# A change to a kernel

A Trainium2 kernel in raw Bass. Each change is traced through the code before it is run; then its result is given, and at the end why.

## The inputs

From the reference program:

~~~python
D_MODEL = 2048
BATCH = 1
SEQ = 256
DEPTH = 1
CHUNK = 64
EPS = 1e-6
A_HEADS = 8
A_DK = 128
A_DV = 128
A_CONV = 4
A_QK = A_HEADS * A_DK
A_V = A_HEADS * A_DV
B_HEADS = 4
B_DK = 128
B_DV = 256
B_GATE_RANK = 16
B_GATE_NORM = 16.0
B_QK = B_HEADS * B_DK
B_V = B_HEADS * B_DV
N_GROUPS = 4
EXP_PER_GROUP = 8
N_EXPERTS = N_GROUPS * EXP_PER_GROUP
TOPK_IN_GROUP = 2
D_FF_EXPERT = 512
ROW_BLOCK = 128
IN_SPLITS = (A_QK, A_QK, A_V, A_V, A_HEADS, A_HEADS,
             B_QK, B_QK, B_V, B_V, B_GATE_RANK, D_MODEL, D_MODEL)
IN_COLS = 2 * A_QK + 2 * A_V + 2 * A_HEADS + 2 * B_QK + 2 * B_V + B_GATE_RANK + 2 * D_MODEL
kernel_name = "hybrid_gdn_gla_hiermoe_block"
_drawn_inputs = setup_inputs
def setup_inputs(seed: int = 0) -> dict:
    key = jax.random.key(seed)
    ks = jax.random.split(key, 24)
    L, D = DEPTH, D_MODEL
    nrm = jax.random.normal
    dt = jnp.exp(jax.random.uniform(ks[4], (L, A_HEADS)) * (jnp.log(0.1) - jnp.log(0.001)) + jnp.log(0.001))
    return {
        "x": nrm(ks[0], (BATCH, SEQ, D), jnp.float32),
        "norm_mix": 1.0 + 0.01 * nrm(ks[1], (L, D)),
        "w_in": nrm(ks[2], (L, D, IN_COLS)) * D ** -0.5,
        "conv_a": nrm(ks[3], (L, A_CONV, 2 * A_QK + A_V)) * A_CONV ** -0.5,
        "a_log": jnp.log(jax.random.uniform(ks[5], (L, A_HEADS), minval=1.0, maxval=16.0)),
        "dt_bias": dt + jnp.log(-jnp.expm1(-dt)),
        "a_norm": 1.0 + 0.01 * nrm(ks[6], (L, A_DV)),
        "w_gk2": nrm(ks[7], (L, B_GATE_RANK, B_QK)) * B_GATE_RANK ** -0.5,
        "b_gk": 0.1 * nrm(ks[8], (L, B_QK)),
        "b_norm": 1.0 + 0.01 * nrm(ks[9], (L, B_DV)),
        "w_oa": nrm(ks[10], (L, A_V, D)) * A_V ** -0.5,
        "w_ob": nrm(ks[11], (L, B_V, D)) * B_V ** -0.5,
        "w_out": nrm(ks[12], (L, D, D)) * D ** -0.5,
        "norm_ffn": 1.0 + 0.01 * nrm(ks[13], (L, D)),
        "w_rg": nrm(ks[14], (L, D, N_GROUPS)) * D ** -0.5,
        "b_rg": 0.01 * nrm(ks[15], (L, N_GROUPS)),
        "w_re": nrm(ks[16], (L, D, N_GROUPS, EXP_PER_GROUP)) * D ** -0.5,
        "b_re": 0.01 * nrm(ks[17], (L, N_GROUPS, EXP_PER_GROUP)),
        "w1": nrm(ks[18], (L, N_EXPERTS, D, D_FF_EXPERT)) * D ** -0.5,
        "w3": nrm(ks[19], (L, N_EXPERTS, D, D_FF_EXPERT)) * D ** -0.5,
        "w2": nrm(ks[20], (L, N_EXPERTS, D_FF_EXPERT, D)) * D_FF_EXPERT ** -0.5,
        "norm_final": 1.0 + 0.01 * nrm(ks[21], (D,)),
    }
def setup_inputs(seed=0):
    import zlib
    import numpy as np
    out = dict(_drawn_inputs(seed))
    spreads = {}
    factors = {'norm_mix': 3.005,
     'a_norm': 8.0,
     'b_norm': 4.419,
     'norm_ffn': 3.853,
     'b_rg': 64.0,
     'b_re': 39.336,
     'norm_final': 30.522}
    for name, (base, spread) in spreads.items():
        noise = np.random.default_rng([zlib.crc32(name.encode()), seed]).standard_normal(out[name].shape)
        drawn = base * np.exp(spread * noise) if base else spread * noise
        out[name] = __import__('jax').numpy.asarray(drawn.astype(out[name].dtype))
    for name, factor in factors.items():
        out[name] = (out[name] * factor).astype(out[name].dtype)
    return out
~~~

## The kernel

This version passes the check below. Parts that the changes do not touch are left out, as marked.

~~~python
from contextlib import ExitStack
import concourse.bass as bass
from concourse import mybir
F32 = mybir.dt.float32
F32R = mybir.dt.float32r
I32 = mybir.dt.int32
ALU = mybir.AluOpType
ACT = mybir.ActivationFunctionType
AX = mybir.AxisListType
P = 128
D = 2048
SEQ = 256
NM = SEQ // P
KT = D // P
CB = 512
# ... lines 16 to 26 left out
GH = 4
NG = A_HEADS // GH
GU = GH * NM
# ... lines 30 to 42 left out
LEVELS = [1 << i for i in range(7)]
# ... lines 44 to 59 left out
    which, i, _ = BLOCKS[b]
# ... lines 61 to 84 left out
] + [
    {f"{k}.0": v for k, v in
     {"gcb": 9, "ssq": 2, "vtok": 1, "khT": 1, "PT": 1, "dU2": 1, "dU4": 1, "dU8": 1, "dU16": 1, "dU32": 1,
      "dU64": 1, "Y1": 1, "o": 3}.items()},
    {f"{k}.1": v for k, v in
     {"gcb": 8, "ssq": 1, "vtok": 1, "khT": 1, "PT": 0, "dU2": 1, "dU4": 1, "dU8": 1, "dU16": 1, "dU32": 1,
      "dU64": 1, "Y1": 1, "o": 2}.items()},
# ... lines 92 to 104 left out
def build(nc, x, norm_mix, w_in, conv_a, a_log, dt_bias, a_norm, w_gk2, b_gk, b_norm, w_oa, w_ob, w_out,
# ... lines 106 to 116 left out
    with ExitStack() as ctx:
        semaphores = {}
        def sem(name):
            if name not in semaphores:
                semaphores[name] = ctx.enter_context(nc.semaphore(name))
            return semaphores[name]
        FREE = 53200
        ARENA = nc.sbuf_base + (-nc.sbuf_base) % 32
        arena = ctx.enter_context(nc.sbuf_tensor("arena", [P, FREE], F32))
        rounds_i = ctx.enter_context(nc.sbuf_tensor("rounds_i", [P, 2], I32))
        def cut(at, size):
            return arena[:, at:at + size], at + size
# ... lines 129 to 136 left out
        oaT_f, at = cut(OAB, A_HEADS * SEQ)
        obT_f, at = cut(at, A_HEADS * SEQ)
# ... lines 139 to 143 left out
        ringA, at = cut(RA, RING_A * CHUNK)
# ... lines 145 to 156 left out
        x1 = arena[:, OAB:OAB + NM * D].rearrange("p (m d) -> p m d", m=NM)
        at = consts
        ident, at = cut(at, P)
# ... lines 160 to 165 stand in the diff
            mask[b], at = cut(at, P)
        wsm, at = cut(at, KT * (GROUPS + NE))
        cw, at = cut(at, 3 * A_HEADS * TAPS)
        zs, at = cut(at, NM * NSM)
        nmix, at = cut(at, KT)
        nffn, at = cut(at, KT)
        anorm, at = cut(at, 1)
        bnorm, at = cut(at, 2)
        bgk, at = cut(at, B_HEADS)
        alog, at = cut(at, A_HEADS)
        dtb, at = cut(at, A_HEADS)
        half16 = NM * A_HEADS
        beta, at = cut(at, half16)
        gdec, at = cut(at, half16)
        xa, at = cut(at, half16)
        na, at = cut(at, half16)
        gcol, at = cut(at, half16)
        gdif, at = cut(at, half16)
        eg, at = cut(at, half16)
        ekd, at = cut(at, half16)
        bhalf, at = cut(at, half16)
        beg, at = cut(at, half16)
        ss1, at = cut(at, NM)
        rstd, at = cut(at, NM)
        rstdh, at = cut(at, NM)
        ssqk, at = cut(at, 16)
        rqk, at = cut(at, 16)
        rms, at = cut(at, 16)
        rmf, at = cut(at, 16)
        pw, at = cut(at, 16)
        ss2, at = cut(at, NM)
        rstd2, at = cut(at, NM)
        nfft, at = cut(at, KT)
        ssp, at = cut(at, NM * NC)
        bias, at = cut(at, GROUPS + NE)
        rbc, at = cut(at, SEQ)
        rbcq, at = cut(at, SEQ)
        rdiag, at = cut(at, NM * P)
# ... lines 204 to 208 left out
        at = RM
        Z1_AT = at
        Z1, at = cut(at, 6 * NM * CB)
# ... lines 212 to 222 left out
        temps(TEMPS, [("bqT", 1024), ("bkT", 1024), ("bT", 1024), ("bE", 1024), ("attn", 1024), ("btmp", 1024),
                      ("bS", 1024), ("bo", 2048), ("bth", 2048), ("wgk2", 512),
                      ("blrT", 256)])
        names["kdT"], names["kdtok"] = names["btmp"][:, 0:512], names["btmp"][:, 512:1024]
        temps(TEMPS, [("zT0", 1024), ("zT1", 1024), ("zT2", 1024), ("kbg", 1024), ("kdec", 512), ("nwT", 512),
                      ("aS", 512), ("gB", 1024), ("Dm", 1024), ("DT", 1024), ("L1", 1024), ("U", 1024), ("T", 1024),
                      ("Y", 1024)])
        names["inter"] = names["nwT"]
        convw = arena[0:TAPS, TEMPS:TEMPS + 3 * AQ]
        T_ = names
# ... lines 233 to 241 left out
        at = RM + EARLY_SLOTS * MS
# ... lines 243 to 246 left out
        sqs, at = cut(at, CB)
# ... lines 248 to 250 left out
        at = SPLIT0
        xeT, at = cut(at, KT * P)
# ... lines 253 to 258 left out
        aT, at = cut(at, FT * P)
        hid, at = cut(at, FF)
# ... lines 261 to 264 left out
        sel, at = cut(at, NM * P)
        pos, at = cut(at, NM * NE)
        Wt, at = cut(at, NM * NE)
        Mt, at = cut(at, NM * NE)
        assert at <= consts, (at, consts)
        selg, at = cut(RM + (EARLY_SLOTS + 2) * MS, NM * P)
# ... lines 271 to 273 left out
        at = MASKS
# ... lines 275 to 282 left out
        assert at <= MASKS + len(LEVELS) * P, at
# ... lines 284 to 293 left out
        def pair(step):
            return psum[:, (4 + 2 * (STEPS.index(step) % 2)) * CB:(4 + 2 * (STEPS.index(step) % 2)) * CB + 2 * CB]
        def drained(step):
            base, _, g = step.partition(".")
            g = int(g or 0)
            if base[0] == "Y" and base != "Y1":
                return "Y", 2 * (g * 6 + LEVELS.index(int(base[1:])))
            if base in ("Y1",) or base[:2] == "dU":
                return "U", g * 7 + (1 if base == "Y1" else LEVELS.index(int(base[2:])) + 1)
            if base[:2] == "Tt":
                return "T", g * 6 + LEVELS.index(int(base[2:]))
            if base[:2] == "lv":
                return "attn_tmp", (1 if base == "lv_eye" else LEVELS.index(int(base[2:])) + 2)
# ... lines 307 to 311 left out
            i = STEPS.index(step)
            return f"pair{i % 2}_full", i // 2 + 1
        def wait(eng, what):
# ... lines 315 to 322 stand in the diff
        CH_MIX = BCH * len(BLOCKS)
        MERGE, at_chunk = [], CH_MIX
        for c in list(range(PRE, NC)) + list(range(PRE)):
# ... lines 326 to 355 left out
        @block.sync
        def _(sp):
# ... lines 358 to 392 left out
            def load_pair(pair, n, u, lo, hi, first=False):
                for j in range(lo, hi):
                    part, e = divmod(j, 2)
# ... lines 396 to 455 left out
        @block.gpsimd
        def _(pool):
            links = [0]
            def link(ins):
                links[0] += 1
                ins.then_inc(sem("pool_link"), 1)
                pool.wait_ge(sem("pool_link"), links[0])
            nc.gpsimd.memset(ident, 0.0)
# ... lines 464 to 466 left out
            nc.gpsimd.affine_select(out=ident, in_=ident, compare_op=ALU.not_equal, fill=1.0, base=0,
                                    pattern=[[-1, P]], channel_multiplier=1).then_inc(sem("ident"), 1)
            link(nc.gpsimd.affine_select(out=upT, in_=upT, compare_op=ALU.is_ge, fill=0.0, base=0,
                                         pattern=[[1, P]], channel_multiplier=-1))
            def masks(upper):
                for b in LEVELS:
                    i = nc.gpsimd.memset(mask[b], 1.0)
                link(i)
                for part in range(2):
                    for b in LEVELS:
                        mb = P // (2 * b)
                        if upper:
                            base, st = ((-1000, [[-2 * b, mb], [1000, 2], [0, b]]) if part == 0
                                        else (b - 1, [[2 * b, mb], [0, 2], [0, b]]))
                        else:
                            base, st = ((-b, [[-2 * b, mb], [-1000, 2], [0, b]]) if part == 0
                                        else (2 * b - 1, [[2 * b, mb], [0, 2], [0, b]]))
                        v = mask[b].rearrange("p (m s r) -> p m s r", s=2, r=b)
# ... lines 485 to 490 stand in the diff
            def small(dst, src, name):
                pool.dma_start(dst, src, allow_slow_non_contiguous=True).then_inc(sem(name), 16)
            w3d = wsm[:, 0:KT * NSM].rearrange("p (k c) -> p k c", k=KT)
# ... lines 494 to 506 left out
            link(nc.gpsimd.tensor_scalar(ss1, ss1, 1.0 / D, EPS, ALU.mult, ALU.add))
            link(nc.gpsimd.tensor_tensor(rstd, ss1, pw[:, 0:NM], ALU.pow))
            nc.gpsimd.tensor_scalar(rstdh, rstd, 0.5, None, ALU.mult).then_inc(sem("rstd"), 1)
# ... lines 510 to 515 stand in the diff
                wait(pool, ("expD", g + 1))
                bv = mh(beta)[:, :, g * GH:(g + 1) * GH].rearrange("p n h -> p h n").unsqueeze(3)\
                    .to_broadcast([P, GH, NM, P])
                nc.gpsimd.tensor_tensor(T_["Dm"].rearrange("p (h n t) -> p h n t", h=GH, n=NM),
# ... lines 520 to 528 stand in the diff
                    .then_inc(sem("DTm"), 1)
                wait(pool, ("ssqk", g + 1))
                nc.gpsimd.tensor_tensor(rqk, ssqk, pw, ALU.pow).then_inc(sem("rqk"), 1)
                wait(pool, ("ktok", g + 1))
                k4 = T_["zT0"][:, 0:1024].rearrange("p (h n t) -> p h n t", h=GH, n=NM)
                nc.gpsimd.tensor_tensor(T_["kbg"].rearrange("p (h n t) -> p h n t", h=GH, n=NM), k4,
                                        mh(beg)[:, :, g * GH:(g + 1) * GH].rearrange("p n h -> p h n")
                                        .unsqueeze(3).to_broadcast([P, GH, NM, P]), ALU.mult)
                nc.gpsimd.tensor_tensor(units(T_["kdec"], GH), k4[:, :, 0, :],
                                        mh(ekd)[:, 0, g * GH:(g + 1) * GH].unsqueeze(2).to_broadcast([P, GH, P]),
                                        ALU.mult).then_inc(sem("k_scaled"), 1)
                wait(pool, ("A", g + 1))
                for i, b in list(enumerate(LEVELS))[1:-1]:
                    if i >= 2:
                        wait(pool, full(f"Y{LEVELS[i - 2]}.{g}"))
# ... lines 544 to 552 stand in the diff
                link(nc.gpsimd.tensor_tensor(rms[:, 0:8], rms[:, 0:8], rqk[:, 0:8], ALU.mult))
                link(nc.gpsimd.tensor_scalar(rms[:, 0:8], rms[:, 0:8], 1.0 / A_D, EPS, ALU.mult, ALU.add))
                link(nc.gpsimd.tensor_tensor(rmf[:, 0:8], rms[:, 0:8], pw[:, 0:8], ALU.pow))
                nc.gpsimd.tensor_tensor(rmf[:, 0:8], rmf[:, 0:8], rqk[:, 0:8], ALU.mult).then_inc(sem("a_rf"), 1)
# ... lines 557 to 562 left out
            nc.gpsimd.tensor_tensor(wr, wr, nfft.unsqueeze(2).to_broadcast([P, KT, GROUPS + NE]), ALU.mult)\
# ... lines 564 to 571 left out
            io = iota.unsqueeze(1).to_broadcast([P, 2, CAP])
            def select(n, p):
                pool.wait_ge(sem("gath"), n * 4 + 4)
                pool.wait_ge(sem("combT"), n + 1)
                for m in range(NM):
                    nc.gpsimd.tensor_tensor(
                        s4[:, m], io, pos[:, bass.ds(m * NE + 2 * p, 2)].unsqueeze(2).to_broadcast([P, 2, CAP]),
                        ALU.subtract)
# ... lines 580 to 582 left out
                for m in range(NM):
                    i = nc.gpsimd.tensor_tensor(
                        g4[:, m], s4[:, m],
                        Wt[:, bass.ds(m * NE + 2 * p, 2)].unsqueeze(2).to_broadcast([P, 2, CAP]), ALU.mult)
                i.then_inc(sem("selg"), 1)
                for m in range(NM):
                    col = pos[:, bass.ds(m * NE + 2 * p, 2)]
                    nc.gpsimd.tensor_tensor(col, col, iota[:, CAP - 1:CAP].to_broadcast([P, 2]), ALU.subtract)
# ... lines 591 to 597 left out
            for k in range(2):
                cs = slice(k * CB, (k + 1) * CB)
# ... lines 600 to 607 left out
        @block.scalar
        def _(act):
# ... lines 610 to 614 left out
            def evac(b):
# ... lines 616 to 623 left out
                dst = zsl(which, i)
# ... lines 625 to 641 left out
            wait(act, ("ident", 1))
# ... lines 643 to 694 left out
            for i, b in enumerate(LEVELS):
                if i == 0:
                    sp_.before("lv_eye")
# ... lines 698 to 701 left out
                if i:
                    sp_.before(f"lv{LEVELS[i - 1]}")
# ... lines 704 to 718 left out
            nc.scalar.activation(T_["bqT"], T_["bo"][:, 0:1024], ACT.Square)
            nc.scalar.activation(T_["bkT"], T_["bo"][:, 1024:2048], ACT.Square).then_inc(sem("b_sq"), 1)
            for g in range(NG):
# ... lines 722 to 743 left out
                nc.scalar.activation(T_["Dm"], T_["Dm"], ACT.Exp, scale=-1.0).then_inc(sem("expD"), 1)
# ... lines 745 to 748 left out
                    nc.scalar.activation(T_[f"zT{i}"][:, 0:1024], c[i], ACT.Square).then_inc(sem("sq"), 1)
                result("khT" + s)
                nc.scalar.activation(T_["zT1"][:, 0:1024], pair("khT" + s), ACT.Copy).then_inc(sem("khT"), 1)
# ... lines 752 to 758 stand in the diff
                    wait(act, full(f"Y{b}" + s))
                    nc.scalar.activation(T_["Y"][0:rows, n:2 * n], pair(f"Y{b}" + s)[0:rows, 512:512 + n], ACT.Copy)\
                        .then_inc(sem("Y"), 1)
                    sp_.before(f"Y{b}" + s)
                    sp_.rest()
                result("u0" + s)
                nc.scalar.activation(T_["T"][:, 0:512], pair("u0" + s)[:, 0:512], ACT.Copy).then_inc(sem("u0"), 1)
# ... lines 766 to 771 left out
                nc.scalar.activation(T_["T"][:, 512:1024], pair("v1" + s)[:, 0:512], ACT.Copy).then_inc(sem("v1"), 1)
# ... lines 773 to 775 left out
                nc.scalar.activation(T_["zT1"][:, 0:1024], T_["Y"], ACT.Square).then_inc(sem("a_sq"), 1)
# ... lines 777 to 889 left out
        def _(dve):
            links = [0]
            def link(ins):
                links[0] += 1
                ins.then_inc(sem("dve_link"), 1)
                dve.wait_ge(sem("dve_link"), links[0])
            tt = nc.vector.tensor_tensor
            ts = nc.vector.tensor_scalar
            stt = nc.vector.scalar_tensor_tensor
# ... lines 899 to 914 left out
            tt(w_lo[0][:, 0:2 * CB], ringA[:, 0, 0:2 * CB], w_hi[0][:, 0:2 * CB].bitcast(F32), ALU.subtract)\
# ... lines 916 to 918 left out
            tt(w_lo[0][:, 2 * CB:], ringA[:, 0, 2 * CB:], w_hi[0][:, 2 * CB:].bitcast(F32), ALU.subtract)\
                .then_inc(sem("w_lo"), 1)
            def evac(b):
# ... lines 922 to 927 left out
                dst, scale = zsl(which, i), rbc
                if which == "gla":
                    dve.wait_ge(sem("rbc"), 1)
                    wait(dve, full("cw"))
                    dst, scale = (T_["bqT"], rbcq) if i == 0 else (T_["bkT"], rbc)
                banks = psum[:, 2 * (b % 2) * CB:(2 * (b % 2) + 2) * CB]
                tt(dst.rearrange("p (h t) -> p h t", h=GH), banks.rearrange("p (h t) -> p h t", h=GH),
                   scale.unsqueeze(1).to_broadcast([P, GH, SEQ]), ALU.mult).then_inc(sem("zT"), 1)
# ... lines 936 to 944 left out
            tt(small_w[1], wsm[:, 0:KT * NSM], small_w[0].bitcast(F32), ALU.subtract).then_inc(sem("small_split"), 1)
            wait(dve, ("ident", 1))
            wait(dve, ("rstd", 1))
            for m in range(NM):
                i = ts(rdiag[:, m * P:(m + 1) * P], ident, rstd[:, m:m + 1], None, ALU.mult)
# ... lines 950 to 958 left out
            link(tt(mh(xa), zs3[:, :, A_HEADS:2 * A_HEADS], dtb.unsqueeze(1).to_broadcast([P, NM, A_HEADS]), ALU.add))
            stt(na, xa, -1.0, xa, ALU.mult, ALU.min).then_inc(sem("gate_cols"), 1)
# ... lines 961 to 965 left out
            link(stt(xa, xa, 0.0, na, ALU.max, ALU.add))
            link(tt(mh(xa), mh(xa), alog.unsqueeze(1).to_broadcast([P, NM, A_HEADS]), ALU.mult))
# ... lines 968 to 970 left out
            tt(gdif, pair("gc")[:, half16:2 * half16], gcol, ALU.subtract).then_inc(sem("gate_cols"), 1)
# ... lines 972 to 976 left out
            tt(b4, pair("gkT").rearrange("p (h t) -> p h t", h=B_HEADS),
               bgk.unsqueeze(2).to_broadcast([P, B_HEADS, SEQ]), ALU.add).then_inc(sem("gkx"), 1)
            dve.wait_ge(sem("gkx"), 1)
            stt(T_["bE"], T_["bT"], -1.0, T_["bT"], ALU.mult, ALU.min).then_inc(sem("gkn"), 1)
            sp_.rest()
            wait(dve, ("softplus_b", 2))
            link(stt(T_["bE"], T_["bT"], 0.0, T_["bE"], ALU.min, ALU.subtract))
            for u in range(GU):
                sl = slice(u * P, (u + 1) * P)
# ... lines 986 to 1009 stand in the diff
                def halves(t):
                    v = t.rearrange("p (m s r) -> p m s r", s=2, r=b)
                    return v[:, :, 0, :], v[:, :, 1, :]
                (blo, bup), (elo, eup) = halves(T_["bT"]), halves(T_["bE"])
                ref = blo[:, :, b - 1:b].to_broadcast([P, nb, b])
                if i:
                    dve.wait_ge(sem("qkm"), i)
                tt(elo, ref, blo, ALU.subtract)
                tt(eup, bup, ref, ALU.subtract).then_inc(sem("bdist"), 1)
                dve.wait_ge(sem("bE"), i + 1)
                if i:
                    result(f"lv{LEVELS[i - 1]}")
                tt(halves(km)[0], halves(T_["bkT"])[0], elo, ALU.mult)
                tt(halves(qm)[1], halves(T_["bqT"])[1], eup, ALU.mult).then_inc(sem("qkm"), 1)
# ... lines 1024 to 1026 left out
            add_level(len(LEVELS) - 1)
            bu = T_["bT"].rearrange("p (h n t) -> p h n t", h=B_HEADS, n=NM)
            eu = T_["bE"].rearrange("p (h n t) -> p h n t", h=B_HEADS, n=NM)
            dve.wait_ge(sem("qkm"), len(LEVELS))
            nc.vector.tensor_copy(eu[:, :, 1, :], bu[:, :, 1, :])
            tt(eu[:, :, 0, :], bu[:, :, 0, P - 1:P].to_broadcast([P, B_HEADS, P]), bu[:, :, 0, :], ALU.subtract)\
                .then_inc(sem("edges"), 1)
            dve.wait_ge(sem("bE"), 8)
            tt(units(T_["kdT"], B_HEADS), T_["bkT"].rearrange("p (h n t) -> p h n t", h=B_HEADS, n=NM)[:, :, 0, :],
               eu[:, :, 0, :], ALU.mult)
            result("lv64")
            q4 = qm.rearrange("p (h n t) -> p h n t", h=B_HEADS, n=NM)
            tt(q4[:, :, 1, :], T_["bqT"].rearrange("p (h n t) -> p h n t", h=B_HEADS, n=NM)[:, :, 1, :],
# ... lines 1040 to 1043 left out
            link(stt(T_["bth"], T_["bth"], 1.0, bg, ALU.add, ALU.mult))
            sp_.before("bo1")
            dve.wait_ge(sem("b_sq"), 1)
            nc.vector.reduce_sum(rms[:, 0:4], T_["bqT"].rearrange("p (h e) -> p h e", h=B_HEADS), axis=AX.X)
            link(nc.vector.reduce_sum(rms[:, 4:8], T_["bkT"].rearrange("p (h e) -> p h e", h=B_HEADS), axis=AX.X))
# ... lines 1049 to 1051 left out
            link(tt(o3, o3, rmf[:, 0:8].unsqueeze(2).to_broadcast([P, 8, B_DV]), ALU.mult))
# ... lines 1053 to 1058 left out
            for i in range(2):
# ... lines 1060 to 1063 left out
                for hf in range(2):
                    src = pair(f"obT{i}").rearrange("p (h f t) -> p h f t", h=2, f=2)[:, :, hf, :]
                    dst = obT[:, 4 * i:4 * i + 4, :].rearrange("p (h f) t -> p h f t", f=2)[:, :, hf, :]
                    j = ts(dst, src, bnorm[:, hf:hf + 1], 0.5, ALU.mult, ALU.mult)
                j.then_inc(sem("obT"), 1)
            for g in range(NG):
# ... lines 1070 to 1072 left out
                hs_g = slice(g * GH, (g + 1) * GH)
                def per_unit(t):
                    return mh(t)[:, :, hs_g].rearrange("p n h -> p h n").unsqueeze(3).to_broadcast([P, GH, NM, P])
# ... lines 1076 to 1078 left out
                for what, op, dst in (("Dn", ALU.max, "Dm"), ("DTn", ALU.min, "DT")):
                    link(tt(u4(T_[dst]), u4(pair("gcb" + s)), per_unit(gcol), ALU.subtract))
                    i = ts(T_[dst], T_[dst], 0.0, None, op)
# ... lines 1082 to 1084 left out
                for w in range(3):
# ... lines 1086 to 1088 left out
                    for back in range(1, TAPS):
                        if back < 3:
                            sp_.before("ssq" + s, most=1)
                        for h in range(GH):
                            wk = cwv[:, w, g * GH + h, TAPS - 1 - back:TAPS - back]
                            i = stt(c4[:, h, back:], z4[:, h, 0:SEQ - back], wk, c4[:, h, back:], ALU.mult, ALU.add)
# ... lines 1095 to 1097 left out
                for w in range(3):
                    dve.wait_ge(sem("tconv"), 3 * g + w + 1)
                    stt(c[w], c[w], 1.0, T_[f"zT{w}"], ALU.add, ALU.mult).then_inc(sem("silu"), 1)
# ... lines 1101 to 1104 left out
                tt(units(T_["zT0"][:, 0:1024]), units(pair("ktok" + s)),
                   rqk[:, 8:16].unsqueeze(2).to_broadcast([P, GU, P]), ALU.mult).then_inc(sem("ktok"), 1)
                result("vtok" + s)
                tt(u4(T_["zT2"][:, 0:1024]), u4(pair("vtok" + s)), per_unit(bhalf), ALU.mult)\
                    .then_inc(sem("vtok"), 1)
# ... lines 1110 to 1141 stand in the diff
                   mh(eg)[:, 1, hs_g].unsqueeze(2).to_broadcast([P, GH, P]), ALU.mult).then_inc(sem("inter"), 1)
                wait(dve, full("o" + s))
                nc.vector.tensor_copy(u4(T_["Y"])[:, :, 0, :], u4(pair("o" + s))[:, :, 0, :])
                dve.wait_ge(sem("inter"), g + 1)
                tt(u4(T_["Y"])[:, :, 1, :], u4(pair("o" + s))[:, :, 1, :], units(T_["inter"], GH), ALU.add)\
# ... lines 1147 to 1149 left out
                link(stt(T_["L1"], T_["L1"], 1.0, Zb[:, 3 * 1024:4 * 1024], ALU.add, ALU.mult))
                dve.wait_ge(sem("a_sq"), g + 1)
                nc.vector.reduce_sum(rms[:, 0:8], units(T_["zT1"][:, 0:1024]), axis=AX.X).then_inc(sem("a_ms"), 1)
                wait(dve, ("a_rf", g + 1))
                link(tt(units(T_["Y"]), units(T_["Y"]), rmf[:, 0:8].unsqueeze(2).to_broadcast([P, GU, P]), ALU.mult))
                tt(u4(T_["Y"]), u4(T_["Y"]), T_["L1"].rearrange("p (n h t) -> p h n t", h=GH, n=NM), ALU.mult)\
# ... lines 1156 to 1163 left out
            for i, o in enumerate((oaT_f, obT_f)):
                dve.wait_ge(sem("o_hi"), i + 1)
                tt(o_lo[i], o, o_hi[i].bitcast(F32), ALU.subtract).then_inc(sem("o_lo"), 1)
            def low_columns(j):
                c = MERGE[j][0]
                dve.wait_ge(sem("mTh"), j + 1)
                stt(hTl[:, CT * c:CT * (c + 1), :].rearrange("p k t -> p (k t)"), psum[:, 6 * CB:8 * CB], 0.5,
                    hTh[:, CT * c:CT * (c + 1), :].rearrange("p k t -> p (k t)").bitcast(F32), ALU.mult,
                    ALU.subtract).then_inc(sem("mT"), 1)
            for j, (c, a_at, b_at, end) in enumerate(MERGE):
                cs = slice(c * CB, (c + 1) * CB)
# ... lines 1175 to 1178 left out
                for m in range(NM):
                    i = stt(gateA[:, m, cs], gateA[:, m, cs], 1.0, bank(2 + m), ALU.add, ALU.mult)
# ... lines 1181 to 1188 left out
                for m in range(NM):
                    i = stt(tyb[:, m, :], gate_b[:, m, :], 1.0, bank(4 + m), ALU.add, ALU.mult)
# ... lines 1191 to 1199 left out
            for c in range(NC):
                cs = slice(c * CB, (c + 1) * CB)
# ... lines 1202 to 1228 left out
            def gathered(n, b):
                dve.wait_ge(sem("gath"), n * 4 + (b + 5))
                tt(xeT[:, 4 * b:4 * b + 4, :], bank(2 + b % 2).rearrange("p (k s) -> p k s", k=4),
                   nffn[:, 4 * b:4 * b + 4].unsqueeze(2).to_broadcast([P, 4, P]), ALU.mult).then_inc(sem("xe"), 1)
# ... lines 1233 to 1250 left out
            tt(m_(rt["d"]), lg, gm, ALU.subtract).then_inc(sem("r_diff"), 1)
# ... lines 1252 to 1267 left out
            tt(rt["dm"], rt["m2"], rt["m1"], ALU.subtract).then_inc(sem("r_diff"), 1)
# ... lines 1269 to 1305 left out
            def expert_pair(n, u, more):
                dve.wait_ge(sem("hth"), n + 1)
                stt(hid, hid, 1.0, bank(0), ALU.add, ALU.mult).then_inc(sem("hs"), 1)
# ... lines 1309 to 1314 left out
                def low_part(k):
                    dve.wait_ge(sem("yev"), n * NC + k + 1)
                    stt(y_lo[k], bank(4 + k), rt["gate"][:, u:u + 1], y_hi[k].bitcast(F32), ALU.mult,
                        ALU.subtract).then_inc(sem("ylo"), 1)
# ... lines 1319 to 1354 left out
        def _(pe):
            mm, tr = nc.tensor.matmul, nc.tensor.transpose
# ... lines 1357 to 1399 left out
            def keep_running(times):
                for _ in range(times):
                    tr(bank(0)[:, 0:P], ident, ident)
            pe.wait_ge(sem("ident"), 1)
            keep_running(18)
            for m in range(NM):
                pe.wait_ge(sem(f"x_in{m}"), 16)
                for i in range(8):
                    for k in range(2):
                        j = tr(bank(i)[:, (k * NM + m) * P:(k * NM + m + 1) * P], xs0[:, m, 2 * i + k::KT], ident)
                    if m == NM - 1:
                        j.then_inc(sem("xTp"), 1)
            for half in range(2):
                for m in range(NM):
# ... lines 1414 to 1417 left out
                    for k in (2 * half, 2 * half + 1):
                        cs, ms = slice(k * CB, (k + 1) * CB), slice(m * P, (m + 1) * P)
# ... lines 1420 to 1441 left out
            for j in range(3 * A_HEADS):
                i = tr(pair("cw")[:, j * TAPS:(j + 1) * TAPS], convw[:, j * P:(j + 1) * P], ident[0:TAPS, 0:TAPS])
# ... lines 1444 to 1446 left out
            for m in range(NM):
                i = tr(pair("smallT")[:, m * NSM:(m + 1) * NSM], T_["bo"][0:NSM, m * P:(m + 1) * P],
                       ident[0:NSM, 0:NSM])
# ... lines 1450 to 1453 left out
            for m in range(NM):
                i = tr(pair("blrT")[0:RANK, m * P:(m + 1) * P], zs3[:, m, 2 * A_HEADS:NSM], ident)
# ... lines 1456 to 1458 left out
            pe.wait_ge(sem("pool_setup"), 1)
# ... lines 1460 to 1469 left out
            done("gkT", i)
            fill("gkT")
            open_pair("lv_eye")
# ... lines 1473 to 1479 stand in the diff
            for j, b in enumerate(LEVELS):
                st = f"lv{b}"
                open_pair(st)
                pe.wait_ge(sem("qkm"), j + 1)
                for u in range(GU):
                    sl = slice(u * P, (u + 1) * P)
                    if b == LEVELS[-1]:
# ... lines 1487 to 1493 stand in the diff
            wait(pe, ("edges", 2))
            for h in range(B_HEADS):
                i = tr(pair("kd")[:, h * P:(h + 1) * P], T_["kdT"][:, h * P:(h + 1) * P], ident)
# ... lines 1497 to 1508 left out
            wait(pe, ("attn", len(LEVELS)))
            for n in range(NM):
                st = f"bo{n}"
                open_pair(st)
                if n:
                    wait(pe, ("bS", 1))
                for h in range(B_HEADS):
                    u = h * NM + n
                    sl = slice(u * P, (u + 1) * P)
                    o = pair(st)[:, h * B_DV:(h + 1) * B_DV]
                    i = mm(o, T_["attn"][:, sl], vrow(n, h), start=True, stop=(n == 0))
                    if n:
                        i = mm(o, qm[:, sl], T_["bS"][:, h * B_DV:(h + 1) * B_DV], start=False, stop=True)
                done(st, i)
                fill(st)
            wait(pe, ("b_out", 1))
            for j in range(2):
                st = f"obT{j}"
                open_pair(st)
                for h in range(2):
                    for f in range(2):
                        for n in range(NM):
                            src = T_["bo"][:, n * 1024 + (2 * j + h) * B_DV + f * P:][:, 0:P]
                            i = tr(pair(st)[:, ((h * 2 + f) * NM + n) * P:((h * 2 + f) * NM + n + 1) * P], src, ident)
                done(st, i)
                fill(st)
            for g in range(NG):
# ... lines 1536 to 1538 left out
                def per_u(step, f, us=range(GU)):
                    for u in us:
                        i = f(u, slice(u * P, (u + 1) * P))
                    done(step + s, i)
                    fill(step + s)
                def lvl(step, f):
                    open_pair(step + s)
                    o = pair(step + s)
                    per_u(step, lambda u, sl: f(o, u, sl))
                lvl("gcb", lambda o, u, sl: mm(o[:, sl], mh(gdec)[:, u % NM, g * GH + u // NM:g * GH + u // NM + 1]
                                               .to_broadcast([P, P]), upT, start=True, stop=True))
# ... lines 1550 to 1552 left out
                for j in range(2):
                    for u in range(GU):
# ... lines 1555 to 1558 left out
                lvl("ktok", lambda o, u, sl: tr(o[:, sl], c[1][:, sl], ident))
                pe.wait_ge(sem("silu"), 3 * g + 3)
                lvl("vtok", lambda o, u, sl: tr(o[:, sl], c[2][:, sl], ident))
                lvl("khT", lambda o, u, sl: tr(o[:, sl], T_["zT0"][:, sl], ident))
                wait(pe, ("khT", g + 1))
                kh = T_["zT1"]
# ... lines 1565 to 1583 stand in the diff
                    def level_du(o, u, sl):
# ... lines 1585 to 1599 stand in the diff
                pe.wait_ge(sem("U"), 7 * g + 7)
                pe.wait_ge(sem("k_scaled"), g + 1)
                kb = T_["kbg"]
                def per_head(step, f):
                    open_pair(step + s)
                    o = pair(step + s)
                    for h in range(GH):
                        i = f(o[:, h * P:(h + 1) * P], slice(h * P, (h + 1) * P), slice((2 * h) * P, (2 * h + 1) * P),
                              slice((2 * h + 1) * P, (2 * h + 2) * P))
# ... lines 1609 to 1611 left out
                per_head("u0", lambda o, hh, u0, u1: mm(o, T_["U"][:, u0], v[:, u0], start=True, stop=True))
                per_head("wT", lambda o, hh, u0, u1: mm(o, kb[:, u1], T_["U"][:, u1], start=True, stop=True))
                wait(pe, ("u0", g + 1))
                per_head("S", lambda o, hh, u0, u1: mm(o, T_["kdec"][:, hh], T_["T"][:, hh], start=True, stop=True))
                open_pair("v1" + s)
                o = pair("v1" + s)
                heads = [(slice(h * P, (h + 1) * P), slice((2 * h + 1) * P, (2 * h + 2) * P)) for h in range(GH)]
                for hh, u1 in heads:
                    mm(o[:, hh], T_["U"][:, u1], v[:, u1], start=(hh.start == 0), stop=False)
# ... lines 1621 to 1629 left out
                lvl("o", lambda o, u, sl: mm(o[:, sl], T_["DT"][:, sl],
                                             T_["T"][:, (u % NM) * 512 + (u // NM) * P:][:, 0:P], start=True,
                                             stop=True))
                wait(pe, ("a_out", g + 1))
                lvl("oaT", lambda o, u, sl: tr(o[:, sl], T_["Y"][:, sl], ident))
# ... lines 1635 to 1638 left out
            def transpose_merged(j):
# ... lines 1640 to 1643 left out
                for k in range(CT):
                    for m in range(NM):
                        i = tr(bank(6 + k // 2)[:, ((k % 2) * NM + m) * P:((k % 2) * NM + m + 1) * P],
                               gateA[:, m, (CT * c + k) * P:(CT * c + k + 1) * P], ident)
# ... lines 1648 to 1891 left out
~~~

## The check

Each version is built for the chip and then run in the instruction-level simulator with its race detector on. The run must end, and the outputs must be finite and agree with the reference within bounds. A version can fail by a data race, a semaphore race, a deadlock, NaN or inf, wrong values, a read of memory that it has not written, or a refusal by the build. The simulator fills memory that was never written with NaN and refuses most reads of bytes that still belong to an earlier tile. The race detector takes semaphore waits and drains, with what follows from them, as order. Queue order serves between TensorE's matmuls and transposes, except in the row-tile case below; on another engine it does not order a compute instruction's write after an earlier compute instruction's read, whatever the distance. It also counts as data races, when nothing orders them, two engines on one PSUM bank and 32-partition quadrant, reads included; two matmuls from different row tiles of one tiling mode into one bank and quadrant; and two Pool instructions in which different Q7 cores both read or both write the same 16 partitions, the cores being counted from each operand's start partition. A wait on an engine's compute instruction covers its earlier compute instructions. Most reads of SBUF or PSUM bytes last written under another tensor's name are refused, padding included.

## Change 1, to the kernel above

~~~diff
--- before.py
+++ after.py
@@ -160,6 +160,7 @@
         upT, at = cut(at, P)
         ones, at = cut(at, P)
         iota, at = cut(at, CAP)
+        identc, at = cut(at, P // 2)
         MASKS = at
         mask = {}
         for b in LEVELS:
@@ -315,8 +316,15 @@
             eng.wait_ge(sem(what[0]), what[1])
         U3 = "p (u t) -> p u t"
         HP = P // 2
+        ROWS = (slice(0, HP), slice(HP, P))
         def lower(t, u):
             return t[0:HP, u * HP:(u + 1) * HP]
+        def block_of(t, u, r):
+            return t[ROWS[r], u * HP:(u + 1) * HP]
+        Uc, Yc = T_["Y"][:, 512:1024], T_["Y"][:, 0:512]
+        Tc, attnc, tmpc = T_["T"][:, 0:512], T_["btmp"][:, 512:1024], T_["btmp"][:, 0:512]
+        def over_units(t):
+            return t[:, 0:HP].unsqueeze(1).to_broadcast([P, GU, HP])
         def units(t, u=GU):
             return t.rearrange(U3, u=u)
         block = ctx.enter_context(nc.Block())
@@ -485,6 +493,11 @@
                         i = nc.gpsimd.affine_select(out=v, in_=v, compare_op=ALU.is_ge, fill=0.0, base=base,
                                                     pattern=st, channel_multiplier=1 - 2 * part)
                     link(i)
+                for b in LEVELS[:-1]:
+                    link(nc.gpsimd.tensor_copy(mask[b][HP:P, 0:HP], mask[b][HP:P, HP:P]))
+            wait(pool, ("ident", 1))
+            for r in range(2):
+                link(nc.gpsimd.tensor_copy(identc[ROWS[r], :], ident[ROWS[r], r * HP:(r + 1) * HP]))
             masks(upper=True)
             nc.gpsimd.iota(iota, pattern=[[1, CAP]], base=1, channel_multiplier=0,
                            allow_small_or_imprecise_dtypes=True).then_inc(sem("pool_setup"), 1)
@@ -510,6 +523,13 @@
             nc.gpsimd.memset(Z1[:, 0:2048], 0.0).then_inc(sem("pool_setup"), 1)
             wait(pool, ("b_ms", 1))
             nc.gpsimd.tensor_tensor(rmf[:, 0:8], rms[:, 0:8], pw[:, 0:8], ALU.pow).then_inc(sem("b_rf"), 1)
+            def diagonal_blocks(dst, m):
+                def block(r):
+                    return nc.gpsimd.tensor_tensor(
+                        units(dst[:, 0:512])[ROWS[r]], units(T_["Dm"])[ROWS[r], :, r * HP:(r + 1) * HP],
+                        m[ROWS[r], 0:HP].unsqueeze(1).to_broadcast([HP, GU, HP]), ALU.mult)
+                link(block(0))
+                return block(1)
             wait(pool, ("attn", len(LEVELS)))
             masks(upper=False)
             for g in range(NG):
@@ -520,9 +540,8 @@
                                         T_["Dm"].rearrange("p (h n t) -> p h n t", h=GH, n=NM), bv,
                                         ALU.mult).then_inc(sem("DA"), 1)
                 pool.wait_ge(sem("DA"), g + 1)
-                nc.gpsimd.tensor_tensor(units(T_["gB"]), units(T_["Dm"]),
-                                        mask[1].unsqueeze(1).to_broadcast([P, GU, P]), ALU.mult)\
-                    .then_inc(sem("D1"), 1)
+                diagonal_blocks(T_["gB"], mask[1]).then_inc(sem("D1"), 1)
+                pool.wait_ge(sem("D1"), g + 1)
                 wait(pool, ("expDT", g + 1))
                 nc.gpsimd.tensor_tensor(units(T_["DT"]), units(T_["DT"]),
                                         upT.unsqueeze(1).to_broadcast([P, GU, P]), ALU.mult)\
@@ -544,9 +563,8 @@
                         if i == 2:
                             wait(pool, ("T", g * 6 + 1))
                     dst = T_["gB"] if i % 2 == 0 else T_["L1"]
-                    nc.gpsimd.tensor_tensor(units(dst), units(T_["Dm"]),
-                                            mask[b].unsqueeze(1).to_broadcast([P, GU, P]), ALU.mult)\
-                        .then_inc(sem("L"), 1)
+                    diagonal_blocks(dst, mask[b]).then_inc(sem("L"), 1)
+                    pool.wait_ge(sem("L"), 5 * g + i)
                 wait(pool, ("a_ms", g + 1))
                 link(nc.gpsimd.tensor_scalar(rqk[:, 0:8], rqk[:, 0:8], QSCALE, None, ALU.mult))
                 link(nc.gpsimd.tensor_tensor(rms[:, 0:8], rms[:, 0:8], rqk[:, 0:8], ALU.mult))
@@ -752,7 +770,7 @@
                 for i, b in enumerate(LEVELS[1:]):
                     if i == 0:
                         sp_.before(f"Y{b}" + s)
-                    rows, n = (HP, 256) if b == LEVELS[-1] else (P, 512)
+                    rows, n = HP if b == LEVELS[-1] else P, 256
                     act.wait_ge(sem("Y_half"), g * 6 + i + 1)
                     nc.scalar.activation(T_["Y"][0:rows, 0:n], pair(f"Y{b}" + s)[0:rows, 0:n], ACT.Copy)\
                         .then_inc(sem("Y"), 1)
@@ -986,24 +1004,27 @@
                 i = nc.vector.tensor_tensor_scan(T_["bT"][:, sl], ones, T_["bE"][:, sl], 0.0, ALU.mult, ALU.add)
             link(i)
             result("lv_eye")
-            tt(units(T_["attn"]), units(pair("lv_eye")), ident.unsqueeze(1).to_broadcast([P, GU, P]), ALU.mult)\
-                .then_inc(sem("attn_tmp"), 1)
             qm, km = Z1[:, 0:1024], Z1[:, 1024:2048]
             wait(dve, ("pool_setup", 2))
+            tt(units(attnc), units(pair("lv_eye")[:, 0:512]), over_units(identc), ALU.mult).then_inc(sem("attn_tmp"), 1)
+            nc.vector.memset(units(T_["attn"])[HP:P, :, 0:HP], 0.0)
             dve.wait_ge(sem("zT"), 2)
             def add_level(i):
                 b = LEVELS[i]
                 result(f"lv{b}")
                 if b == LEVELS[-1]:
-                    nc.vector.tensor_copy(units(T_["attn"])[0:HP, :, HP:P], units(pair(f"lv{b}")[0:HP, 0:512]))\
-                        .then_inc(sem("attn_tmp"), 1)
+                    nc.vector.tensor_copy(units(T_["attn"])[0:HP, :, HP:P], units(pair(f"lv{b}")[0:HP, 0:512]))
+                    for r in range(2):
+                        j = nc.vector.tensor_copy(units(T_["attn"])[ROWS[r], :, r * HP:(r + 1) * HP],
+                                                  units(attnc)[ROWS[r]])
+                    j.then_inc(sem("attn_tmp"), 1)
                     dve.wait_ge(sem("attn_tmp"), i + 2)
                     nc.vector.memset(rms[:, 15:16], 0.0).then_inc(sem("attn"), 1)
                     return
-                tt(units(T_["btmp"]), units(pair(f"lv{b}")), mask[b].unsqueeze(1).to_broadcast([P, GU, P]), ALU.mult)\
+                tt(units(tmpc), units(pair(f"lv{b}")[:, 0:512]), over_units(mask[b]), ALU.mult)\
                     .then_inc(sem("attn_tmp"), 1)
                 dve.wait_ge(sem("attn_tmp"), i + 2)
-                tt(T_["attn"], T_["attn"], T_["btmp"], ALU.add).then_inc(sem("attn"), 1)
+                tt(attnc, attnc, tmpc, ALU.add).then_inc(sem("attn"), 1)
                 dve.wait_ge(sem("attn"), i + 1)
             for i, b in enumerate(LEVELS):
                 nb = 1024 // (2 * b)
@@ -1110,32 +1131,40 @@
                 result("A" + s)
                 wait(dve, ("DA", g + 1))
                 dve.wait_ge(sem("D1"), g + 1)
-                tt(T_["gB"], pair("A" + s), T_["gB"], ALU.mult).then_inc(sem("L_first"), 1)
+                for r in range(2):
+                    i = tt(units(T_["gB"][:, 0:512])[ROWS[r]], units(pair("A" + s))[ROWS[r], :, r * HP:(r + 1) * HP],
+                           units(T_["gB"][:, 0:512])[ROWS[r]], ALU.mult)
+                i.then_inc(sem("L_first"), 1)
                 tt(T_["Dm"], pair("A" + s), T_["Dm"], ALU.mult).then_inc(sem("A"), 1)
                 result("PT" + s)
                 wait(dve, ("DTm", g + 1))
                 tt(T_["DT"], pair("PT" + s), T_["DT"], ALU.mult).then_inc(sem("PT"), 1)
-                idb = ident.unsqueeze(1).to_broadcast([P, GU, P])
+                if g == 0:
+                    nc.vector.memset(units(T_["U"])[HP:P, :, 0:HP], 0.0)
                 result("Y1" + s)
                 dve.wait_ge(sem("L_first"), g + 1)
-                stt(units(T_["U"]), units(pair("Y1" + s)), -1.0, idb, ALU.mult, ALU.add).then_inc(sem("U"), 1)
-                stt(units(T_["T"]), units(T_["gB"]), -1.0, idb, ALU.mult, ALU.add).then_inc(sem("T"), 1)
+                stt(units(Uc), units(pair("Y1" + s)[:, 0:512]), -1.0, over_units(identc), ALU.mult, ALU.add)\
+                    .then_inc(sem("U"), 1)
+                stt(units(Tc), units(T_["gB"][:, 0:512]), -1.0, over_units(identc), ALU.mult, ALU.add)\
+                    .then_inc(sem("T"), 1)
                 for i, b in enumerate(LEVELS[1:]):
                     if i:
                         wait(dve, full(f"Tt{b}" + s))
                         dve.wait_ge(sem("T"), 6 * g + i)
                         if b == LEVELS[-1]:
-                            nc.vector.tensor_copy(units(T_["T"])[0:HP, :, 0:HP], units(pair(f"Tt{b}" + s)[0:HP, 0:512]))\
-                                .then_inc(sem("T"), 1)
+                            tt(Tc[0:HP], Tc[0:HP], pair(f"Tt{b}" + s)[0:HP, 0:512], ALU.subtract).then_inc(sem("T"), 1)
+                            for r in range(2):
+                                nc.vector.tensor_copy(units(T_["U"])[ROWS[r], :, r * HP:(r + 1) * HP],
+                                                      units(Uc)[ROWS[r]])
                         else:
-                            nc.vector.tensor_copy(T_["T"], pair(f"Tt{b}" + s)).then_inc(sem("T"), 1)
+                            tt(Tc, Tc, pair(f"Tt{b}" + s)[:, 0:512], ALU.subtract).then_inc(sem("T"), 1)
                     wait(dve, full(f"dU{b}" + s))
                     dve.wait_ge(sem("U"), 7 * g + i + 1)
                     if b == LEVELS[-1]:
                         ts(units(T_["U"])[0:HP, :, HP:P], units(pair(f"dU{b}" + s)[0:HP, 0:512]), -1.0, None, ALU.mult)\
                             .then_inc(sem("U"), 1)
                     else:
-                        tt(T_["U"], T_["U"], pair(f"dU{b}" + s), ALU.subtract).then_inc(sem("U"), 1)
+                        tt(Uc, Uc, pair(f"dU{b}" + s)[:, 0:512], ALU.subtract).then_inc(sem("U"), 1)
                     sp_.before(f"dU{b}" + s)
                 wait(dve, full("oi" + s))
                 tt(units(T_["inter"], GH), units(pair("oi" + s)[:, 0:512], GH),
@@ -1473,7 +1502,9 @@
             wait(pe, evicted(3))
             for u in range(GU):
                 sl = slice(u * P, (u + 1) * P)
-                i = mm(pair("lv_eye")[:, sl], T_["bkT"][:, sl], T_["bqT"][:, sl], start=True, stop=True)
+                for r in range(2):
+                    part = slice(u * P + r * HP, u * P + (r + 1) * HP)
+                    i = mm(block_of(pair("lv_eye"), u, r), T_["bkT"][:, part], T_["bqT"][:, part], start=True, stop=True)
             done("lv_eye", i)
             fill("lv_eye")
             qm, km = Z1[:, 0:1024], Z1[:, 1024:2048]
@@ -1487,7 +1518,9 @@
                         i = mm(lower(pair(st), u), km[:, u * P:u * P + HP], qm[:, u * P + HP:(u + 1) * P], start=True,
                                stop=True)
                     else:
-                        i = mm(pair(st)[:, sl], km[:, sl], qm[:, sl], start=True, stop=True)
+                        for r in range(2):
+                            part = slice(u * P + r * HP, u * P + (r + 1) * HP)
+                            i = mm(block_of(pair(st), u, r), km[:, part], qm[:, part], start=True, stop=True)
                 done(st, i)
                 fill(st)
             open_pair("kd")
@@ -1565,19 +1598,27 @@
                 lvl("A", lambda o, u, sl: mm(o[:, sl], kh[:, sl], kh[:, sl], start=True, stop=True))
                 lvl("PT", lambda o, u, sl: mm(o[:, sl], kh[:, sl], c[0][:, sl], start=True, stop=True))
                 pe.wait_ge(sem("L_first"), g + 1)
-                lvl("Y1", lambda o, u, sl: tr(o[:, sl], T_["gB"][:, sl], ident))
+                wait(pe, ("pool_setup", 2))
+                def two_blocks(f):
+                    for r in range(2):
+                        i = f(r)
+                    return i
+                lvl("Y1", lambda o, u, sl: two_blocks(
+                    lambda r: mm(block_of(o, u, r), block_of(T_["gB"], u, r), identc[ROWS[r], :], start=True, stop=True)))
                 for j, b in enumerate(LEVELS[1:]):
                     last = b == LEVELS[-1]
                     L = T_["gB"] if (j + 1) % 2 == 0 else T_["L1"]
                     if not last:
                         pe.wait_ge(sem("L"), 5 * g + j + 1)
-                    pe.wait_ge(sem("U"), 7 * g + j + 1)
                     def level_y(o, u, sl):
+                        at = o[:, (u // (GU // 2)) * CB:]
+                        v = u % (GU // 2)
                         if last:
-                            i = mm(lower(o[:, (u // (GU // 2)) * CB:], u % (GU // 2)), T_["Dm"][HP:P, u * P:u * P + HP],
-                                   T_["U"][HP:P, u * P + HP:(u + 1) * P], start=True, stop=True)
+                            i = mm(lower(at, v), T_["Dm"][HP:P, u * P:u * P + HP], block_of(Uc, u, 1), start=True,
+                                   stop=True)
                         else:
-                            i = mm(o[:, sl], L[:, sl], T_["U"][:, sl], start=True, stop=True)
+                            i = two_blocks(lambda r: mm(block_of(at, v, r), block_of(L, u, r), block_of(Uc, u, r),
+                                                        start=True, stop=True))
                         if u == GU // 2 - 1:
                             i.then_inc(sem("Y_half"), 1)
                         return i
@@ -1585,15 +1626,17 @@
                         if u % (GU // 2) == 0:
                             pe.wait_ge(sem("Y"), 2 * (6 * g + j) + u // (GU // 2) + 1)
                         if last:
-                            return mm(lower(o, u), T_["T"][0:HP, u * P:u * P + HP], lower(T_["Y"], u), start=True,
-                                      stop=True)
-                        return mm(o[:, sl], T_["T"][:, sl], T_["Y"][:, sl], start=True, stop=True)
+                            return mm(lower(o, u), lower(Tc, u), lower(Yc, u), start=True, stop=True)
+                        return two_blocks(lambda r: mm(block_of(o, u, r), block_of(Tc, u, r), block_of(Yc, u, r),
+                                                       start=True, stop=True))
                     def level_t(o, u, sl):
                         if last:
-                            return tr(lower(o, u), T_["U"][0:HP, u * P:u * P + HP], ident[0:HP, 0:HP])
-                        return tr(o[:, sl], T_["U"][:, sl], ident)
+                            return mm(lower(o, u), lower(Yc, u), lower(Tc, u), start=True, stop=True)
+                        return two_blocks(lambda r: mm(block_of(o, u, r), block_of(Yc, u, r), block_of(Tc, u, r),
+                                                       start=True, stop=True))
                     if j:
                         lvl(f"Tt{b}", level_t)
+                    pe.wait_ge(sem("U"), 7 * g + j + 1)
                     lvl(f"Y{b}", level_y)
                     pe.wait_ge(sem("T"), 6 * g + j + 1)
                     lvl(f"dU{b}", level_du)
~~~

### Trace

1. Hunks in order.
- Constants: `identc` (64 columns) is cut after `iota`, shifting `MASKS`.
- Helpers: `ROWS`, `block_of`, and the aliases `Uc`=Y[512:1024], `Yc`=Y[0:512], `Tc`=T[0:512], `attnc`=btmp[512:1024], `tmpc`=btmp[0:512].
- Pool: `masks` copies a diagonal block left, and `identc` is built. `diagonal_blocks` replaces the full products into gB/L1, with waits on D1 and L.
- ACT: n becomes 256 for every Y level.
- DVE: attn accumulates compactly and expands at level 64. L_first, U and T are compact, and U expands at level 64.
- PE: lv_eye, lv{b}, Y1, Y, dU and Tt become 64-wide blocks. Tt becomes a product of Yc and Tc, and the wait on U moves after Tt.

2. Space. `identc` adds 256 bytes per partition inside an arena of fixed size. The fixed origins and the end of the constants are left out, so no total can be formed. Growth is small.

3. Masks and identc. For b up to 32 the mask repeats every 64 columns, so copying [64:128, 64:128] to [64:128, 0:64] gives rows 64..127 their own block. Each copy is linked. `identc[ROWS[r]]` takes the diagonal block of ident after `wait(pool, ("ident", 1))`. Every copy keeps its partitions. The iota that increments `pool_setup` comes later on Pool, and both DVE and PE wait for `pool_setup` 2 before reading identc.

4. Are the PE blocks legal in PSUM? Block r of Y1, Y, dU and Tt contracts over partitions 64r..64r+63 and writes partitions 64r..64r+63, so the two row tiles use different quadrants of the bank. Y64 contracts rows 64:128 into rows 0:64 for all units, one row tile only. The Trainium skill's PSUM page makes the collision a matter of bank and quadrant, and within one step no two row tiles share both. Successive steps alternate pairs.

5. Y layout. Units 0..3 land at columns 0..255 of the first bank, units 4..7 at 512..767. ACT copies [0:256] to Y[0:256] and [512:768] to Y[256:512], which is u*64 for u=0..7. Uc in Y[512:1024] is untouched by ACT.

6. Algebra of Tt. With U = T^T, Y = L^T U, so Y^T T = T L T. The new T is T minus that. Tt{b} at level j therefore needs Y and T from level j-1. PE waited for both Y halves before the previous dU. ACT overwrites Yc only after `Y_half`, which follows Tt in PE order. DVE overwrites Tc only after `full(Tt)`. The values are right.

7. The attn path. attn_tmp counts 1 for eye, 2..7 for levels 0..5, 8 for the last, matching `i + 2`. attnc is written at level 5 with `attn` 6 and followed by `dve.wait_ge(sem("attn"), i + 1)`, so the expansion reads settled bytes. The lower-left block of attn is zeroed. kdT overwrites tmpc only after its last read was waited. kdtok, the same bytes as attnc, comes after PE's kd transposes, which wait for `edges`, and DVE passed attn_tmp 8 before that.

8. Pool products. `link(block(0))` orders the first half, and D1 or L sits on the second. L is 5g+i for i=1..5, equal to the wait. The guards before rewriting gB stay: `full(Y1)` and T 6g+1 at i=2, `full(Y4)` at i=4.

9. U's lower-left zeros. The memset at g=0 lies at TEMPS columns 9728..10751, inside old bth. DVE's last reads of bth precede `b_out`, which PE waits for before obT, and DVE consumes obT. PE reads the full U after U 7g+7, which covers the memset. No printed line writes that block between groups.

10. The expansion of U. On DVE, with g=0:
- i=4: T rises to 5, then `wait(dve, full("dU32"))`, `dve.wait_ge(sem("U"), 5)`, then `tt(Uc, Uc, pair(...), ALU.subtract)` raises U to 6.
- i=5: `wait(dve, full("Tt64"))`, `dve.wait_ge(sem("T"), 5)`, the Tc subtract raises T to 6, then two `tensor_copy(units(T_["U"])..., units(Uc)[ROWS[r]])` read Uc. Only afterwards does `dve.wait_ge(sem("U"), 7 * g + i + 1)`, U at 6, appear.

Does any earlier wait imply U 6? T 5 was incremented before the Uc subtract. T 6 is not waited by DVE there.

11. Could `full(Tt64)` imply it? Before the change PE waited for U 7g+j+1 ahead of Tt, so at j=5 Tt64 completed only after U 6. Now `pe.wait_ge(sem("U"), 7 * g + j + 1)` stands after `lvl(f"Tt{b}", level_t)`. Before Tt64, PE's last U wait is U 5 at j=4, and its T wait there is T 5. The pair of Tt64 was last used by Y32 (order Y32, dU32, Tt64, alternating pairs), which `drained` assigns to the ACT sem "Y". The drain of dU32 is U 6, and it gates Y64, not Tt64. The body of `open_pair` is left out, but the alternation shows which pair it must guard. Nothing printed closes the gap.

12. Is DVE queue order enough? The Trainium skill's VectorE page says the drain does not make a same-engine read-after-write safe without a semaphore. The kernel itself waits on U before every in-place update of Uc. Between the Uc write and the copies lie `sp_.before("dU32")` and the Tc subtract. The filler's body is left out. The Tc subtract's increment is not waited on by DVE before the copies. So the copies read Uc with its writer unordered, for g=0 and again for g=1.

13. Remaining places. Yc and Uc reuse the bytes of the final Y of the previous group. DVE's first Uc write at g=1 follows `full(Y1.1)`, after oaT.0 on PE. ACT's u0 copy into Tc follows dU64 on PE. Both are ordered. No wait cycle comes from moving the U wait later, which only loosens PE.

14. Weighing. Values, shapes and counts hold. The one fault is the read of Uc by the expansion copies, whose ordering formerly would have come through PE's U wait before Tt64. It lies in program order on every schedule, unless an unseen filler wait happens to cover it. The forecast is a data race on Uc (T_["Y"][:, 512:1024]) at level 64 of group 0.

Verdict before the run: it fails with a data race (chance of passing: 14 in 100).

### Result

The version failed with a data race.

~~~text
RaceCondition: Single-core race (core 0)
READ(arena) without proper synchronization with prior op WRITE(arena) which is DVE instruction #233, but this READ is only synchronized with DVE instructions through #232.
Prior Instruction I-2327 : DVE TensorTensor wait:S[U]>=5 out=[dt.float32@arena_set+30720:[[53200, 128], [1, 512]]] in=[dt.float32@arena_set+30720:[[53200, 128], [1, 512]], dt.float32@psum_set+2048:[[4096, 128], [1, 512]]] op=AluOpType.subtract  update:S[U]++1
Current Instruction I-2333 : DVE TensorCopy out=[dt.float32@arena_set+28160:[[53200, 64], [128, 8], [1, 64]]] in=[dt.float32@arena_set+30720:[[53200, 64], [1, 512]]] 
~~~

## Trying a fix

Step 10 found this fault. I-2327, DVE #233, is dU32's subtract into Uc at 30720, raising U to 6. I-2333 is the r=0 copy into U at 28160, synchronized through #232 only. The copies need U at 7g+6 first; both groups share this line.

~~~diff
--- before.py
+++ after.py
@@ -1154,4 +1154,5 @@
                         if b == LEVELS[-1]:
                             tt(Tc[0:HP], Tc[0:HP], pair(f"Tt{b}" + s)[0:HP, 0:512], ALU.subtract).then_inc(sem("T"), 1)
+                            dve.wait_ge(sem("U"), 7 * g + i + 1)
                             for r in range(2):
                                 nc.vector.tensor_copy(units(T_["U"])[ROWS[r], :, r * HP:(r + 1) * HP],
~~~

At i=5 the wait asks for 7g+6, the value the dU32 subtract leaves, so it orders both copies and cannot block. The later identical wait stays harmless. U 7g+7 still follows the copies and covers them for PE. No count or space changes. The remaining risk is a second fault hidden behind the first, in the matmul row tiles, the Pool halves of the later steps or the left-out fillers; the printed orders there hold. Chance of passing: 85 in 100.

The patched version passed the check.

The run confirms that the one wait closes the race and that no second fault lay behind it, in either group; the patched version was not run on a chip. The patch cures the fault and keeps the whole change. It gives up only the freedom of the two copies to start before the level-32 update of `Uc` completes, which they need. The other expansion, from `attnc`, already follows a wait on `attn` 6, so no other printed place needs mending.

## Why change 1 failed

The deciding rule, from the check's race detector and the Trainium skill's VectorE page, is that queue order does not by itself make a DVE read safe after a DVE write. For the check, a wait, a drain or what follows from them has to cover the writer.

Before the change these lines were protected because U was updated in place behind `dve.wait_ge(sem("U"), 7 * g + i + 1)`, there was no expansion copy, and PE held that same count before Tt64.

On a chip harm is unlikely (not run): that page measured stale reads between consecutive ops and says one intervening DVE op removes them, and the Tc subtract stands between. It gives no guarantee.

The trace in hindsight. Step 3 is worded falsely where it says the mask repeats every 64 columns: the mask is block-diagonal, so on rows 64..127 columns 0..63 do not hold what columns 64..127 hold, which is why the copy is needed. Its conclusion, that the copy gives those rows their own block, stands. Step 6 is worded falsely where it says that PE waited for both Y halves before the previous dU: `level_du` waits for the second half only ahead of unit 4, inside that dU. Both waits still precede the next Tt, so its conclusion stands. Steps 10 to 12 decided the case, and they hold. Recounted, U starts 9728 and Uc 12288 columns after TEMPS, a difference of 2560.

Steps 11 and 12 left open whether `open_pair` or the filler orders the pair. The first result settles that neither does in group 0. The failing version stopped there, so its group 1 was not shown; the patched version passed with both groups. Step 9 rested partly on left-out lines for the last reads of bth, and the patched version's pass bears it out. Step 2 formed no total, and the build accepted the space.

To carry over. When a change moves a consumer engine's wait later, or adds a same-engine read of a buffer that the engine has written, recount which increment every wait before that read really implies, including waits inherited through the other engine.
